# A change to a kernel

A Trainium2 kernel in Tile for eight cores. Each change is traced through the code before it is run; then its result is given, and at the end why.

## The inputs

From the reference program:

~~~python
D_MODEL = 1024
BATCH = 1
SEQ = 1024
DEPTH = 1
D_MIX = D_MODEL
D_A = D_MIX // 2
D_B = D_MIX - D_A
N_HEADS_A = 4
HEAD_DIM_A = D_A // N_HEADS_A
CHUNK = 128
N_GROUPS_B = 4
GROUP_DIM_B = D_B // N_GROUPS_B
D_IN = 3 * D_A + 2 * D_B
EPS = 1e-6
kernel_name = "hybrid_gmlp_fnet_encoder_layer"
_first_inputs = setup_float32
_narrow_inputs = setup_float32
_drawn_inputs = setup_float32
def setup_float32(seed: int = 0) -> dict:
    key = jax.random.key(0)
    ks = jax.random.split(key, 16)
    f32 = jnp.float32
    x = jax.random.normal(ks[0], (BATCH, SEQ, D_MODEL), f32)
    pre_g = 1.0 + 0.02 * jax.random.normal(ks[1], (DEPTH, D_MODEL), f32)
    post_g = 1.0 + 0.02 * jax.random.normal(ks[2], (DEPTH, D_MODEL), f32)
    w_in = jax.random.normal(ks[3], (DEPTH, D_MODEL, D_IN), f32) * D_MODEL ** -0.5
    ln_g = 1.0 + 0.02 * jax.random.normal(ks[4], (DEPTH, D_A), f32)
    ln_b = 0.02 * jax.random.normal(ks[5], (DEPTH, D_A), f32)
    w_s = jax.random.normal(ks[6], (DEPTH, N_HEADS_A, CHUNK, CHUNK), f32) * CHUNK ** -0.5
    b_s = 0.02 * jax.random.normal(ks[7], (DEPTH, N_HEADS_A, CHUNK), f32)
    w_f = jax.random.normal(ks[8], (DEPTH, N_GROUPS_B, GROUP_DIM_B, GROUP_DIM_B), f32) * GROUP_DIM_B ** -0.5
    b_f = 0.02 * jax.random.normal(ks[9], (DEPTH, N_GROUPS_B, GROUP_DIM_B), f32)
    w_out = jax.random.normal(ks[10], (DEPTH, D_MIX, D_MODEL), f32) * D_MIX ** -0.5
    return {"x": x, "pre_g": pre_g, "post_g": post_g, "w_in": w_in,
            "ln_g": ln_g, "ln_b": ln_b, "w_s": w_s, "b_s": b_s,
            "w_f": w_f, "b_f": b_f, "w_out": w_out}
def setup_float32(seed=0):
    import zlib
    import numpy as np
    out = dict(_first_inputs(seed))
    spreads = {}
    factors = {}
    for name, (base, spread) in spreads.items():
        noise = np.random.default_rng([zlib.crc32(name.encode()), seed]).standard_normal(out[name].shape)
        drawn = base * np.exp(spread * noise) if base else spread * noise
        out[name] = __import__('jax').numpy.asarray(drawn.astype(out[name].dtype))
    for name, factor in factors.items():
        out[name] = (out[name] * factor).astype(out[name].dtype)
    return out
def setup_float32(seed=0):
    out = dict(_narrow_inputs(seed))
    wider = {'post_g': 4.42, 'ln_g': 7.21, 'ln_b': 6.11, 'b_s': 6.78, 'b_f': 4.28}
    for name, times in wider.items():
        mean = out[name].mean()
        out[name] = (mean + times * (out[name] - mean)).astype(out[name].dtype)
    return out
def setup_float32(seed=0):
    import zlib
    import numpy as np
    out = dict(_drawn_inputs(seed))
    spreads = {}
    factors = {}
    for name, (base, spread) in spreads.items():
        noise = np.random.default_rng([zlib.crc32(name.encode()), seed]).standard_normal(out[name].shape)
        drawn = base * np.exp(spread * noise) if base else spread * noise
        out[name] = __import__('jax').numpy.asarray(drawn.astype(out[name].dtype))
    for name, factor in factors.items():
        out[name] = (out[name] * factor).astype(out[name].dtype)
    return out
def setup_inputs():
    return {k: jnp.asarray(v).astype(jnp.bfloat16) for k, v in setup_float32(0).items()}
~~~

## The kernel

This version passes the check below.

~~~python
import numpy as np
import ml_dtypes
import concourse.bass as bass
from concourse import mybir
from concourse.libnrt import PhysicalAddress, get_dma_mask_from_physical, logical_to_physical_core_id
BF = mybir.dt.bfloat16
F32 = mybir.dt.float32
ACT = mybir.ActivationFunctionType
ALU = mybir.AluOpType
ENG = mybir.EngineType
EPS = 1e-6
N = 1024
GROUP = [list(range(8))]
ARMS = 512
def input_shard_spec():
    half = (None, "core_a", None, None)
    return {
        "w_s": half,
        "w_f": half,
        "b_s": (None, "core_a", None),
        "b_f": (None, "core_a", None),
        "ln_g": (None, "core_a"),
        "ln_b": (None, "core_a"),
    }
def _tables():
    n = np.arange(N)
    seq = np.zeros((8, 128, 4, 258))
    low = np.zeros((8, 8, 258))
    for r in range(8):
        k = 128 * r + np.arange(129)
        ang = 2 * np.pi * ((n[:, None] * k[None, :]) % N) / N
        both = np.concatenate([np.cos(ang), np.sin(ang)], axis=1)
        for d in range(4):
            q = r ^ d
            seq[r, 1:, d] = both[q * 128 + 1:q * 128 + 128]
            low[r, d * 2] = (both[q * 128] + both[(7 - q) * 128]) / 2
            low[r, d * 2 + 1] = (both[q * 128] - both[(7 - q) * 128]) / 2
    d = np.arange(128)
    a2 = 2 * np.pi * ((d[:, None] * d[None, :]) % 128) / 128
    k = 1.0 / np.sqrt(N * 128.0)
    chan = np.concatenate([np.cos(a2) * k, -np.sin(a2) * k, np.eye(128)], axis=1)
    bf = ml_dtypes.bfloat16
    return seq.reshape(8 * 128, 4 * 258).astype(bf), low.reshape(64, 258).astype(bf), chan.astype(bf)
PIECES = [
    (0, 2, 3, 1),
    (0, 4, 5, 1),
    (0, 6, 7, 1),
    (0, 1, 4, 2),
    (0, 5, 8, 2),
    (1, 1, 4, 1),
    (1, 4, 7, 2),
    (1, 5, 8, 2),
]
EARLY = (2, 4)
def _core(arm, rank):
    logical = arm.logical - arm.logical % 8 + rank
    phys = logical_to_physical_core_id(logical, arm.node_id_4, trn_type="TRN2")
    pa = PhysicalAddress.from_phys(phys, node_id=arm.node_id_4)
    return pa, get_dma_mask_from_physical(arm.pa.phys, phys)
def kernel(tc, ins, outs):
    nc = tc.nc
    out = outs[0]
    seq_np, low_np, chan_np = _tables()
    seq_d = nc.inline_tensor(seq_np, name="seq_dft")
    low_d = nc.inline_tensor(low_np, name="low_dft")
    chan_d = nc.inline_tensor(chan_np, name="chan_dft")
    x_d = ins["x"][0]
    w_in = ins["w_in"][0]
    w_out = ins["w_out"][0]
    with (
        tc.sbuf_pool(name="sb", bufs=1) as sb,
        tc.psum_pool(name="ps", bufs=1) as ps,
    ):
        def S(shape, dt, name):
            return sb.tile(shape, dt, name=name)
        zall = S([128, 4, 512], BF, "zall")
        stall = S([128, 2, 2, 6], F32, "stall")
        yrecv = S([128, N], BF, "yrecv")
        oall = S([128, 8, N], BF, "oall")
        with (
            tc.collective(
                replica_groups=GROUP,
                shared_outs=[zall[:], stall[:], yrecv[:], oall[:]],
                sems=14,
            ) as cc,
            tc.manual_schedule(engines={ENG.PE, ENG.Activation, ENG.DVE, ENG.SP, ENG.Pool}),
        ):
            _body(tc, ins, out, cc, S, ps, seq_d, low_d, chan_d, x_d, w_in, w_out, zall, stall, yrecv, oall)
def _body(tc, ins, out, cc, S, ps, seq_d, low_d, chan_d, x_d, w_in, w_out, zall, stall, yrecv, oall):
    nc = tc.nc
    z_sem, st_sem, done, y_sems, o_sems = cc.sems[0], cc.sems[1], cc.sems[2], cc.sems[3:6], cc.sems[6:14]
    def send(rank_of, dst, src, sem, split=None, block=False):
        for arm in tc.SwitchCoreId([ENG.Pool], n=ARMS):
            me = arm.logical % 8
            transfers = []
            used = 0
            for t, (target, d) in enumerate(rank_of(me)):
                pa, mask = _core(arm, target)
                if split:
                    mask &= split[t]
                used |= mask
                piece = src(d) if callable(src) else src
                transfers.append(
                    bass.RemoteDMATransfer(
                        dma_engine_mask=mask,
                        srcs=[piece],
                        dsts=[bass.Dst(dst(d), rid=pa.rid, pnc=pa.pnc, write_sem=sem.sem)],
                        alu_op=bass.HOSTGEN_ALU_COPY,
                    )
                )
            cc.remote_dma_fused(transfers, local_sem=done)
            cc.wait_inc(done, bin(used).count("1"), acquire_for_writing=[piece], block_collective=block)
    ident = S([128, 128], BF, "ident")
    chan = S([128, 256], BF, "chan")
    vecs = S([12, 128], BF, "vecs")
    x = S([128, 2, N], BF, "x")
    wz = S([128, 8, 256], BF, "wz")
    wvu = S([128, 8, 2, 256], BF, "wvu")
    wg = S([128, 8, 2, 256], BF, "wg")
    ws = S([128, 2, 128], BF, "ws")
    wf = S([128, 2, 128], BF, "wf")
    lnb = S([1, 256], BF, "lnb")
    bs = S([1, 256], BF, "bs")
    seq = S([128, 4, 258], BF, "seq")
    low = S([128, 258], BF, "low")
    zlow = S([128, 256], BF, "zlow")
    wo = S([128, 4, N], BF, "wo")
    pog = S([128, N], BF, "pog")
    nc.scalar.dma_start(out=ident[:], in_=chan_d[:, 256:384])
    nc.scalar.dma_start(out=ws[:], in_=ins["w_s"][0].rearrange("h p q -> p h q"))
    nc.scalar.dma_start(out=vecs[0:8, :], in_=ins["pre_g"][0].rearrange("(j p) -> j p", p=128))
    nc.scalar.dma_start(out=lnb[:], in_=ins["ln_b"][0:1, :])
    nc.scalar.dma_start(out=bs[:], in_=ins["b_s"].rearrange("l h p -> l (h p)"))
    one = S([128, 128], BF, "one")
    mh = S([128, 2], F32, "mh")
    nc.vector.memset(mh[:], -0.5)
    nc.vector.memset(one[:], 1.0)
    junk = S([128, 2], BF, "junk")
    nc.scalar.activation(junk[:], mh[:], ACT.Gelu)
    sp_pid = nc.sync.partition_id()
    nc.sync.dma_start(out=x[:, 0, :], in_=x_d[bass.ds(896 - sp_pid * 128, 128), :])
    nc.sync.dma_start(out=x[:, 1, :], in_=x_d[bass.ds(sp_pid * 128, 128), :])
    sp_half = nc.sync.snap((sp_pid // 4) * 256)
    w4 = w_in.rearrange("(j p) (t e) -> p j t e", p=128, e=512)
    def load_w(dst, j, t):
        nc.sync.dma_start(out=dst, in_=w4[:, j:j + 4, t, bass.ds(sp_half, 256)])
    for j in (0, 4):
        load_w(wz[:, j:j + 4, :], j, 3)
    for j in (0, 4):
        load_w(wvu[:, j:j + 4, 1, :], j, 1)
        load_w(wvu[:, j:j + 4, 0, :], j, 0)
    for j in (0, 4):
        load_w(wg[:, j:j + 4, 0, :], j, 2)
        if j == 0:
            load_w(wg[:, j:j + 4, 1, :], j, 4)
    def bank(name):
        return ps.tile([128, 512], F32, name=name, tag="proj", bufs=4)
    def trbank(name):
        return ps.tile([128, 8, 128], BF, name=name, tag="tr", bufs=2)
    def ybank(c):
        return ps.tile([128, 512], F32, name="y_ps%d" % c, tag="y", bufs=2)
    sq = S([128, N], BF, "sq")
    ssx = S([128, 2], F32, "ssx")
    rst = S([128, 2], F32, "rst")
    hrst = S([128, 2], F32, "hrst")
    vt = S([128, 12], F32, "vt")
    hT = S([128, 2, 8, 128], BF, "hT")
    mirror = S([128, 128], BF, "mirror")
    zs = S([128, 2, 256], BF, "zs")
    warm = ybank(0)
    for _ in range(28):
        nc.tensor.matmul(warm[:, 0:128], one[:], one[:], start=True, stop=True)
    vt_ps = trbank("vt_ps")
    nc.tensor.transpose(vt_ps[:, 0, 0:8], vecs[0:8, :], ident[0:8, 0:8])
    nc.vector.tensor_copy(vt[:, 0:8], vt_ps[:, 0, 0:8])
    def square(i):
        nc.scalar.activation(sq[:], x[:, i, :], ACT.Square, scale=1.0 / 32, accum_out=ssx[:, i:i + 1])
    def x_half(i, j, tag, act=False):
        xt_ps = ps.tile([128, 8, 128], BF, name="xt_ps", tag=tag, bufs=2)
        for k in range(4):
            nc.tensor.transpose(xt_ps[:, k, :], x[:, i, (j + k) * 128:(j + k + 1) * 128], ident[:])
        if act:
            for k in range(j, j + 4):
                nc.scalar.activation(hT[:, i, k, :], xt_ps[:, k - j, :], ACT.Copy, scale=vt[:, k:k + 1])
        else:
            nc.vector.tensor_tensor(
                hT[:, i, j:j + 4, :], xt_ps[:, 0:4, :], vt[:, j:j + 4].unsqueeze(2).to_broadcast([128, 4, 128]), ALU.mult
            )
    wst = S([128, 2, 128], BF, "wst")
    mc = S([128, 3, 256], BF, "mc")
    rw = S([1, 256], BF, "rw")
    tb = S([128, 256], BF, "tb")
    def const_wst():
        t = ps.tile([128, 8, 128], BF, name="wst_ps", tag="y", bufs=2)
        for h in range(2):
            nc.tensor.transpose(t[:, h, :], ws[:, h, :], ident[:])
        nc.vector.tensor_copy(wst[:], t[:, 0:2, :])
    def const_vt():
        p = trbank("vt2_ps")
        nc.tensor.transpose(p[:, 0, 0:12], vecs[:], ident[0:12, 0:12])
        nc.vector.tensor_copy(vt[:, 8:12], p[:, 0, 8:12])
    def const_m():
        p = ybank(1)
        for i in range(2):
            nc.tensor.matmul(p[:, i * 256:(i + 1) * 256], chan[:, i * 128:(i + 1) * 128], wf[:].rearrange("p g e -> p (g e)"), start=True, stop=True)
        nc.scalar.copy(mc[:, 0:2, :].rearrange("p a b -> p (a b)"), p[:])
        nc.scalar.activation(mc[:, 2, :], p[:, 256:512], ACT.Copy, scale=-1.0)
    def const_rw():
        p = ybank(0)
        nc.tensor.matmul(p[0:1, 0:256], one[:, 0:1], wst[:].rearrange("p h q -> p (h q)"), start=True, stop=True)
        nc.scalar.copy(rw[:], p[0:1, 0:256])
    def const_tb():
        p = ybank(1)
        for h in range(2):
            sl = slice(h * 128, h * 128 + 128)
            nc.tensor.matmul(p[:, sl], lnb[:, sl], rw[:, sl], start=True, stop=False)
            nc.tensor.matmul(p[:, sl], one[0:1, 0:128], bs[:, sl], start=False, stop=True)
        nc.scalar.copy(tb[:], p[:, 0:256])
    z_ps = [bank("z_ps%d" % i) for i in range(2)]
    def z_half(i, j0):
        for j in range(j0, j0 + 4):
            nc.tensor.matmul(z_ps[i][:, 0:256], hT[:, i, j, :], wz[:, j, :], start=(j == 0), stop=(j == 7))
    nc.gpsimd.memset(low[:], 0.0)
    nc.gpsimd.memset(zlow[:], 0.0)
    nc.gpsimd.tensor_copy(mirror[:, 0:1], ident[:, 0:1])
    nc.gpsimd.tensor_copy(mirror[:, 1:128], ident[:, 127:0:-1])
    square(0)
    x_half(0, 0, "tr")
    x_half(0, 4, "tr")
    x_half(1, 4, "y", act=True)
    square(1)
    x_half(1, 0, "tr")
    z_half(0, 0)
    const_wst()
    nc.vector.tensor_scalar(rst[:], ssx[:], EPS, None, ALU.add)
    nc.gpsimd.tensor_tensor(rst[:], rst[:], mh[:], ALU.pow)
    z_half(0, 4)
    z_half(1, 0)
    z_half(1, 4)
    nc.vector.tensor_scalar(hrst[:], rst[:], 0.5, None, ALU.mult)
    for i in range(2):
        nc.scalar.activation(zs[:, i, :], z_ps[i][:, 0:256], ACT.Copy, scale=rst[:, i:i + 1])
    def fold():
        nc.tensor.matmul(z_ps[0][:, 256:512], mirror[:], zs[:, 0, :], start=True, stop=True)
        for t, op in enumerate((ALU.add, ALU.subtract)):
            nc.vector.tensor_tensor(zall[:, 0, t * 256:(t + 1) * 256], zs[:, 1, :], z_ps[0][:, 256:512], op)
        send(
            lambda me: [(me ^ d, d) for d in (1, 2, 3)],
            lambda d: zall[:, d, :],
            zall[:, 0, :],
            z_sem,
            split=[0x1F, 0x3E0, 0x7C00],
        )
        cc.wait_inc(z_sem, 15, acquire=[zall[:, 1:4, :]])
        nc.gpsimd.memset(wg[0:1, 4, 1, 0:1], 0.0)
        load_w(wg[:, 4:8, 1, :], 4, 4)
        nc.sync.dma_start(out=chan[:], in_=chan_d[:, 0:256])
        nc.sync.dma_start(out=wf[:], in_=ins["w_f"][0].rearrange("g c e -> c g e"))
        nc.sync.dma_start(out=vecs[8:10, :], in_=ins["ln_g"][0].rearrange("(j p) -> j p", p=128))
        nc.sync.dma_start(out=vecs[10:12, :], in_=ins["b_f"][0])
        nc.sync.dma_start(out=low[0:8, :], in_=low_d[bass.ds(sp_pid * 8, 8), :])
        nc.sync.dma_start(out=seq[:].rearrange("p j k -> p (j k)"), in_=seq_d[bass.ds(sp_pid * 128, 128), :])
        nc.sync.dma_start(out=zlow[0:8, :], in_=zall[0:1].rearrange("o d (t c) -> o (d t) c", t=2))
    def load_wo(j):
        nc.sync.dma_start(out=wo[:, j:j + 2, :], in_=w_out[bass.ds(sp_half + j * 256, 256), :].rearrange("(j p) e -> p j e", p=128))
    vu = S([128, 2, 512], BF, "vu")
    mv = S([128, 2, 2], F32, "mv")
    vr = S([128, 2], F32, "vr")
    vn = S([128, 2, 256], BF, "vn")
    th = S([128, 2, 512], BF, "th")
    sig = S([128, 2, 512], BF, "sig")
    sg = S([128, 2, 512], BF, "sg")
    us = S([128, 2, 256], BF, "us")
    sgT = S([128, 2, 256], BF, "sgT")
    mx = S([128, 2, 256], BF, "mx")
    aT = S([128, 2, 256], BF, "aT")
    bT = S([128, 2, 256], BF, "bT")
    def proj(banks, w, i, j0):
        for j in range(j0, j0 + 4):
            nc.tensor.matmul(banks[i][:], hT[:, i, j, :], w[:, j].rearrange("p t e -> p (t e)"), start=(j == 0), stop=(j == 7))
    vps = [bank("vu_ps%d" % i) for i in range(2)]
    for e in (256, 0):
        for i in range(2):
            for j in range(4):
                nc.tensor.matmul(vps[i][:, e:e + 256], hT[:, i, j, :], wvu[:, j, e // 256, :], start=(e > 0 and j == 0), stop=False)
            if e == 0 and i == 0:
                fold()
        if e:
            const_rw()
    const_tb()
    for i in range(2):
        proj(vps, wvu, i, 4)
        nc.scalar.activation(vu[:, i, :], vps[i][:], ACT.Gelu, scale=rst[:, i:i + 1])
        nc.vector.bn_stats(stall[:, i, 0, :], vu[:, i, 256:512])
    send(
        lambda me: [(7 - me, 0), (7 - me, 1)],
        lambda i: stall[:, 1 - i, 1, :],
        lambda i: stall[:, i, 0, :],
        st_sem,
        split=[0xFF, 0xFF00],
    )
    cc.wait_inc(st_sem, 8, acquire=[stall[:, :, 1, :]])
    nc.gpsimd.memset(wo[0:1, 0:3:2, 0:1], 0.0)
    load_wo(0)
    load_wo(2)
    nc.sync.dma_start(out=pog[:], in_=ins["post_g"][0:1, :].to_broadcast([128, N]))
    gps = [bank("g_ps0"), None]
    def act_gate(i):
        nc.scalar.activation(th[:, i, :], gps[i][:], ACT.Tanh, scale=hrst[:, i:i + 1])
    proj(gps, wg, 0, 0)
    for t in range(2):
        for j in range(4, 8):
            sl = slice(t * 256, t * 256 + 256)
            nc.tensor.matmul(gps[0][:, sl], hT[:, 0, j, :], wg[:, j, t, :], start=False, stop=(t == 1 and j == 7))
    act_gate(0)
    const_vt()
    const_m()
    def norm_v():
        for k in range(2):
            nc.vector.bn_aggr(mv[:, k, :], stall[:, k].rearrange("p a b -> p (a b)"))
        nc.vector.tensor_scalar(vr[:], mv[:, :, 1], EPS, None, ALU.add)
        nc.gpsimd.tensor_tensor(vr[:], vr[:], mh[:], ALU.pow)
    def scale_v():
        for k in range(2):
            nc.vector.tensor_scalar(vn[:, k, :], vu[:, k, 256:512], mv[:, k, 0:1], vr[:, k:k + 1], ALU.subtract, ALU.mult)
    def gate(i):
        nc.vector.tensor_scalar(sig[:, i, :], th[:, i, :], 1.0, hrst[:, i:i + 1], ALU.add, ALU.mult)
        nc.vector.tensor_tensor(sg[:, i, :], sig[:, i, :], gps[i][:], ALU.mult)
    def gate_u(i):
        nc.vector.tensor_tensor(us[:, i, :], sg[:, i, 0:256], vu[:, i, 0:256], ALU.mult)
    def gate_tr(i, part):
        t = trbank("gt_ps")
        for h in range(2):
            a = us[:, i, h * 128:(h + 1) * 128] if part == 0 else sg[:, i, 256 + h * 128:384 + h * 128]
            nc.tensor.transpose(t[:, h, :], a, ident[:])
        t = t[:, 0:2, :].rearrange("p a b -> p (a b)")
        if part:
            nc.scalar.copy(sgT[:, i, :], t)
        return t
    uv = S([128, 2, 258], BF, "uv")
    def dft(g):
        p = bank("uv_ps")
        for d in range(4):
            for t in range(2):
                sl = slice(t * 129, t * 129 + 129)
                lhs = zall[:, d, t * 256 + g * 128:t * 256 + g * 128 + 128]
                nc.tensor.matmul(p[:, sl], lhs, seq[:, d, sl], start=(d == 0 and t == 0), stop=False)
        nc.tensor.matmul(p[:, 0:258], zlow[:, g * 128:g * 128 + 128], low[:], start=False, stop=True)
        nc.scalar.copy(uv[:, g, :], p[:, 0:258])
    def mix(i, m):
        for h in range(2):
            nc.tensor.matmul(m[:, i * 256 + h * 128:i * 256 + h * 128 + 128], vn[:, i, h * 128:(h + 1) * 128], wst[:, h, :], start=True, stop=True)
    def chan_mix(i, p):
        for g in range(2):
            sl = slice(i * 256 + g * 128, i * 256 + g * 128 + 128)
            ml = slice(g * 128, g * 128 + 128)
            u = uv[:, g, 0:128] if i else uv[:, g, 128:0:-1]
            v = uv[:, g, 129:257] if i else uv[:, g, 257:129:-1]
            nc.tensor.matmul(p[:, sl], mc[:, 0, ml], u, start=True, stop=False)
            nc.tensor.matmul(p[:, sl], mc[:, 1 if i else 2, ml], v, start=False, stop=True)
    def mixed(i, m):
        for h in range(2):
            sl = slice(h * 128, h * 128 + 128)
            nc.vector.scalar_tensor_tensor(mx[:, i, sl], m[:, i * 256 + h * 128:i * 256 + h * 128 + 128], vt[:, 8 + h:9 + h], tb[:, sl], ALU.mult, ALU.add)
    def a_part(i, t):
        nc.vector.tensor_tensor(aT[:, i, :], mx[:, i, :], t, ALU.mult)
    def b_part(i, p):
        for g in range(2):
            sl = slice(g * 128, g * 128 + 128)
            nc.vector.scalar_tensor_tensor(bT[:, i, sl], p[:, i * 256 + g * 128:i * 256 + g * 128 + 128], vt[:, 10 + g:11 + g], sgT[:, i, sl], ALU.add, ALU.mult)
    def y_mm(i, y, sl, j, last):
        l = aT[:, i, j * 128:(j + 1) * 128] if j < 2 else bT[:, i, (j - 2) * 128:(j - 1) * 128]
        nc.tensor.matmul(y[:, 0:sl.stop - sl.start], l, wo[:, j, sl], start=(j == 0), stop=last)
    norm_v()
    gate(0)
    gate_u(0)
    scale_v()
    gps[1] = bank("g_ps1")
    proj(gps, wg, 1, 0)
    dft(0)
    dft(1)
    gate_tr(0, 1)
    t = gate_tr(0, 0)
    m = bank("mix_ps")
    mix(0, m)
    mix(1, m)
    mixed(0, m)
    a_part(0, t)
    mixed(1, m)
    proj(gps, wg, 1, 4)
    halves = [slice(0, 256), slice(256, 512)]
    for sl in halves:
        nc.scalar.activation(th[:, 1, sl], gps[1][:, sl], ACT.Tanh, scale=hrst[:, 1:2])
    for sl in halves:
        nc.scalar.activation(sig[:, 1, sl], th[:, 1, sl], ACT.Identity, scale=hrst[:, 1:2], bias=hrst[:, 1:2])
    p = bank("b_ps")
    chan_mix(0, p)
    chan_mix(1, p)
    b_part(0, p)
    for sl in halves:
        nc.vector.tensor_tensor(sg[:, 1, sl], sig[:, 1, sl], gps[1][:, sl], ALU.mult)
    gate_u(1)
    ysend = S([128, N], BF, "ysend")
    cols = [slice(0, 512), slice(512, 768), slice(768, 1024)]
    y0 = [ybank(0), ybank(1), bank("y_ps2")]
    def y_part(i, y, c):
        for j in range(4):
            y_mm(i, y[c], cols[c], j, i == 0 and j == 3)
    for c, sl in enumerate(cols):
        y_part(0, y0, c)
        nc.scalar.copy(ysend[:, sl], y0[c][:, 0:sl.stop - sl.start])
        send(lambda me: [(7 - me, 0)], lambda d: yrecv[:, sl], ysend[:, sl], y_sems[c], block=c == 2)
        if c == 1:
            gate_tr(1, 1)
            t = gate_tr(1, 0)
    a_part(1, t)
    b_part(1, p)
    for c, sl in enumerate(cols):
        cc.wait_inc(y_sems[c], 8, acquire=[yrecv[:, sl]])
    ssy = S([128, 4], F32, "ssy")
    yr = S([128, 1], F32, "yr")
    yg = S([128, N], BF, "yg")
    yn = S([128, N], BF, "yn")
    o = S([128, N], BF, "o")
    h = [slice(0, 512), slice(512, 1024)]
    h = [slice(0, 512), slice(512, 1024)]
    y1 = [bank("y1_ps%d" % c) for c in range(3)]
    pid = nc.partition_id(engines={ENG.SP, ENG.Activation})
    def receive(c):
        w = cols[c].stop - cols[c].start
        nc.tensor.matmul(y1[c][:, 0:w], ident[:], yrecv[:, cols[c]], start=False, stop=True)
        nc.scalar.activation(sq[:, cols[c]], y1[c][:, 0:w], ACT.Square, scale=1.0 / 32, accum_out=ssy[:, c:c + 1])
    def gain(c):
        nc.vector.tensor_tensor(yg[:, cols[c]], y1[c][:, 0:cols[c].stop - cols[c].start], pog[:, cols[c]], ALU.mult)
    y_part(1, y1, 0)
    y_part(1, y1, 1)
    receive(0)
    gain(0)
    receive(1)
    y_part(1, y1, 2)
    receive(2)
    nc.vector.tensor_tensor(ssy[:, 3:4], ssy[:, 0:1], ssy[:, 1:2], ALU.add)
    nc.vector.scalar_tensor_tensor(yr[:], ssy[:, 2:3], EPS, ssy[:, 3:4], ALU.add, ALU.add)
    nc.gpsimd.tensor_tensor(yr[:], yr[:], mh[:, 0:1], ALU.pow)
    gain(1)
    gain(2)
    nc.scalar.activation(yn[:, h[1]], yg[:, h[1]], ACT.Copy, scale=yr[:])
    for sl in (slice(0, 256), slice(256, 512)):
        nc.vector.scalar_tensor_tensor(o[:, sl], yg[:, sl], yr[:], x[:, 1, sl], ALU.mult, ALU.add)
    nc.vector.tensor_tensor(o[:, h[1]], yn[:, h[1]], x[:, 1, h[1]], ALU.add)
    rows = out[0].rearrange("(r p) e -> p r e", p=128)
    for arm in tc.SwitchCoreId([ENG.Pool], n=ARMS):
        me = arm.logical % 8
        if me:
            pa, mask = _core(arm, 0)
            parts = [slice(0, 256), slice(256, 512), h[1]] if me in EARLY else h
            for sl in parts:
                c = sl.start // 512
                sem = [s for s, (k, r0, r1, step) in zip(o_sems, PIECES) if k == c and me in range(r0, r1, step)][0]
                cc.remote_dma_fused(
                    [
                        bass.RemoteDMATransfer(
                            dma_engine_mask=mask,
                            srcs=[o[:, sl]],
                            dsts=[bass.Dst(oall[:, me, sl], rid=pa.rid, pnc=pa.pnc, write_sem=sem.sem)],
                            alu_op=bass.HOSTGEN_ALU_COPY,
                        )
                    ],
                    local_sem=done,
                )
                cc.wait_inc(done, bin(mask).count("1"), acquire_for_writing=[o[:, sl]], block_collective=sl is h[1])
        else:
            for sem, (c, r0, r1, step) in zip(o_sems, PIECES):
                inc = sum((16 if r < 4 else 8) * (2 if c == 0 and r in EARLY else 1) for r in range(r0, r1, step))
                cc.wait_inc(sem, inc, acquire=[oall[:, r, h[c]] for r in range(r0, r1, step)])
    with tc.If(pid == 0):
        nc.sync.dma_start(out=out[0, 0:128, :], in_=o[:])
        for c, r0, r1, step in PIECES:
            eng = nc.sync if r0 % 2 else nc.scalar
            eng.dma_start(out=rows[:, r0:r1:step, h[c]], in_=oall[:, r0:r1:step, h[c]])
~~~

## The check

Each version is built for the chip and then run in the instruction-level simulator with its race detector on. The run must end, and the outputs must be finite and agree with the reference within bounds. A version can fail by a data race, a semaphore race, a deadlock, NaN or inf, wrong values, a read of memory that it has not written, or a refusal by the build. The simulator fills memory that was never written with NaN and refuses most reads of bytes that still belong to an earlier tile. Tile gives a tile its slot at its first write; tiles of one tag take their slots in the order in which the code first writes them, while other ready work may be reordered; a deadlock over slots is found when the kernel is built.

## Change 1, to the kernel above

~~~diff
--- before.py
+++ after.py
@@ -74,19 +74,20 @@
         def S(shape, dt, name):
             return sb.tile(shape, dt, name=name)
         zall = S([128, 4, 512], BF, "zall")
+        zlow = S([128, 256], BF, "zlow")
         stall = S([128, 2, 2, 6], F32, "stall")
         yrecv = S([128, N], BF, "yrecv")
         oall = S([128, 8, N], BF, "oall")
         with (
             tc.collective(
                 replica_groups=GROUP,
-                shared_outs=[zall[:], stall[:], yrecv[:], oall[:]],
+                shared_outs=[zall[:], zlow[:], stall[:], yrecv[:], oall[:]],
                 sems=14,
             ) as cc,
             tc.manual_schedule(engines={ENG.PE, ENG.Activation, ENG.DVE, ENG.SP, ENG.Pool}),
         ):
-            _body(tc, ins, out, cc, S, ps, seq_d, low_d, chan_d, x_d, w_in, w_out, zall, stall, yrecv, oall)
-def _body(tc, ins, out, cc, S, ps, seq_d, low_d, chan_d, x_d, w_in, w_out, zall, stall, yrecv, oall):
+            _body(tc, ins, out, cc, S, ps, seq_d, low_d, chan_d, x_d, w_in, w_out, zall, zlow, stall, yrecv, oall)
+def _body(tc, ins, out, cc, S, ps, seq_d, low_d, chan_d, x_d, w_in, w_out, zall, zlow, stall, yrecv, oall):
     nc = tc.nc
     z_sem, st_sem, done, y_sems, o_sems = cc.sems[0], cc.sems[1], cc.sems[2], cc.sems[3:6], cc.sems[6:14]
     def send(rank_of, dst, src, sem, split=None, block=False):
@@ -119,18 +120,18 @@
     wg = S([128, 8, 2, 256], BF, "wg")
     ws = S([128, 2, 128], BF, "ws")
     wf = S([128, 2, 128], BF, "wf")
-    lnb = S([1, 256], BF, "lnb")
-    bs = S([1, 256], BF, "bs")
+    lnb = S([2, 256], BF, "lnb")
+    rwb = S([2, 256], BF, "rwb")
     seq = S([128, 4, 258], BF, "seq")
     low = S([128, 258], BF, "low")
-    zlow = S([128, 256], BF, "zlow")
     wo = S([128, 4, N], BF, "wo")
     pog = S([128, N], BF, "pog")
     nc.scalar.dma_start(out=ident[:], in_=chan_d[:, 256:384])
     nc.scalar.dma_start(out=ws[:], in_=ins["w_s"][0].rearrange("h p q -> p h q"))
     nc.scalar.dma_start(out=vecs[0:8, :], in_=ins["pre_g"][0].rearrange("(j p) -> j p", p=128))
-    nc.scalar.dma_start(out=lnb[:], in_=ins["ln_b"][0:1, :])
-    nc.scalar.dma_start(out=bs[:], in_=ins["b_s"].rearrange("l h p -> l (h p)"))
+    nc.vector.memset(lnb[:], 1.0)
+    nc.scalar.dma_start(out=lnb[0:1, :], in_=ins["ln_b"][0:1, :])
+    nc.scalar.dma_start(out=rwb[1:2, :], in_=ins["b_s"].rearrange("l h p -> l (h p)"))
     one = S([128, 128], BF, "one")
     mh = S([128, 2], F32, "mh")
     nc.vector.memset(mh[:], -0.5)
@@ -151,8 +152,10 @@
         load_w(wvu[:, j:j + 4, 0, :], j, 0)
     for j in (0, 4):
         load_w(wg[:, j:j + 4, 0, :], j, 2)
-        if j == 0:
-            load_w(wg[:, j:j + 4, 1, :], j, 4)
+        load_w(wg[:, j:j + 4, 1, :], j, 4)
+    nc.sync.dma_start(out=vecs[8:10, :], in_=ins["ln_g"][0].rearrange("(j p) -> j p", p=128))
+    nc.sync.dma_start(out=vecs[10:12, :], in_=ins["b_f"][0])
+    nc.sync.dma_start(out=low[0:8, :], in_=low_d[bass.ds(sp_pid * 8, 8), :])
     def bank(name):
         return ps.tile([128, 512], F32, name=name, tag="proj", bufs=4)
     def trbank(name):
@@ -188,7 +191,6 @@
             )
     wst = S([128, 2, 128], BF, "wst")
     mc = S([128, 3, 256], BF, "mc")
-    rw = S([1, 256], BF, "rw")
     tb = S([128, 256], BF, "tb")
     def const_wst():
         t = ps.tile([128, 8, 128], BF, name="wst_ps", tag="y", bufs=2)
@@ -208,14 +210,13 @@
     def const_rw():
         p = ybank(0)
         nc.tensor.matmul(p[0:1, 0:256], one[:, 0:1], wst[:].rearrange("p h q -> p (h q)"), start=True, stop=True)
-        nc.scalar.copy(rw[:], p[0:1, 0:256])
+        nc.vector.tensor_copy(rwb[0:1, :], p[0:1, 0:256])
     def const_tb():
         p = ybank(1)
         for h in range(2):
             sl = slice(h * 128, h * 128 + 128)
-            nc.tensor.matmul(p[:, sl], lnb[:, sl], rw[:, sl], start=True, stop=False)
-            nc.tensor.matmul(p[:, sl], one[0:1, 0:128], bs[:, sl], start=False, stop=True)
-        nc.scalar.copy(tb[:], p[:, 0:256])
+            nc.tensor.matmul(p[:, sl], lnb[:, sl], rwb[:, sl], start=True, stop=True)
+        return p
     z_ps = [bank("z_ps%d" % i) for i in range(2)]
     def z_half(i, j0):
         for j in range(j0, j0 + 4):
@@ -224,6 +225,9 @@
     nc.gpsimd.memset(zlow[:], 0.0)
     nc.gpsimd.tensor_copy(mirror[:, 0:1], ident[:, 0:1])
     nc.gpsimd.tensor_copy(mirror[:, 1:128], ident[:, 127:0:-1])
+    const_wst()
+    const_rw()
+    tb_ps = const_tb()
     square(0)
     x_half(0, 0, "tr")
     x_half(0, 4, "tr")
@@ -231,7 +235,7 @@
     square(1)
     x_half(1, 0, "tr")
     z_half(0, 0)
-    const_wst()
+    nc.scalar.copy(tb[:], tb_ps[:, 0:256])
     nc.vector.tensor_scalar(rst[:], ssx[:], EPS, None, ALU.add)
     nc.gpsimd.tensor_tensor(rst[:], rst[:], mh[:], ALU.pow)
     z_half(0, 4)
@@ -251,16 +255,19 @@
             z_sem,
             split=[0x1F, 0x3E0, 0x7C00],
         )
-        cc.wait_inc(z_sem, 15, acquire=[zall[:, 1:4, :]])
-        nc.gpsimd.memset(wg[0:1, 4, 1, 0:1], 0.0)
-        load_w(wg[:, 4:8, 1, :], 4, 4)
+        send(
+            lambda me: [(me ^ d, d * 2 + t) for d in (1, 2, 3) for t in range(2)],
+            lambda k: zlow[k:k + 1, :],
+            lambda k: zall[0:1, 0, (k % 2) * 256:(k % 2) * 256 + 256],
+            z_sem,
+            split=[3 << 2 * k for k in range(6)],
+        )
+        cc.wait_inc(z_sem, 27, acquire=[zall[:, 1:4, :], zlow[2:8, :]])
+        nc.gpsimd.memset(seq[0:1, 0, 0:1], 0.0)
+        nc.sync.dma_start(out=zlow[0:2, :], in_=zall[0:1, 0, :].rearrange("o (t c) -> o t c", t=2))
+        nc.sync.dma_start(out=seq[:].rearrange("p j k -> p (j k)"), in_=seq_d[bass.ds(sp_pid * 128, 128), :])
         nc.sync.dma_start(out=chan[:], in_=chan_d[:, 0:256])
         nc.sync.dma_start(out=wf[:], in_=ins["w_f"][0].rearrange("g c e -> c g e"))
-        nc.sync.dma_start(out=vecs[8:10, :], in_=ins["ln_g"][0].rearrange("(j p) -> j p", p=128))
-        nc.sync.dma_start(out=vecs[10:12, :], in_=ins["b_f"][0])
-        nc.sync.dma_start(out=low[0:8, :], in_=low_d[bass.ds(sp_pid * 8, 8), :])
-        nc.sync.dma_start(out=seq[:].rearrange("p j k -> p (j k)"), in_=seq_d[bass.ds(sp_pid * 128, 128), :])
-        nc.sync.dma_start(out=zlow[0:8, :], in_=zall[0:1].rearrange("o d (t c) -> o (d t) c", t=2))
     def load_wo(j):
         nc.sync.dma_start(out=wo[:, j:j + 2, :], in_=w_out[bass.ds(sp_half + j * 256, 256), :].rearrange("(j p) e -> p j e", p=128))
     vu = S([128, 2, 512], BF, "vu")
@@ -285,9 +292,6 @@
                 nc.tensor.matmul(vps[i][:, e:e + 256], hT[:, i, j, :], wvu[:, j, e // 256, :], start=(e > 0 and j == 0), stop=False)
             if e == 0 and i == 0:
                 fold()
-        if e:
-            const_rw()
-    const_tb()
     for i in range(2):
         proj(vps, wvu, i, 4)
         nc.scalar.activation(vu[:, i, :], vps[i][:], ACT.Gelu, scale=rst[:, i:i + 1])
@@ -313,8 +317,6 @@
             sl = slice(t * 256, t * 256 + 256)
             nc.tensor.matmul(gps[0][:, sl], hT[:, 0, j, :], wg[:, j, t, :], start=False, stop=(t == 1 and j == 7))
     act_gate(0)
-    const_vt()
-    const_m()
     def norm_v():
         for k in range(2):
             nc.vector.bn_aggr(mv[:, k, :], stall[:, k].rearrange("p a b -> p (a b)"))
@@ -371,43 +373,43 @@
     def y_mm(i, y, sl, j, last):
         l = aT[:, i, j * 128:(j + 1) * 128] if j < 2 else bT[:, i, (j - 2) * 128:(j - 1) * 128]
         nc.tensor.matmul(y[:, 0:sl.stop - sl.start], l, wo[:, j, sl], start=(j == 0), stop=last)
-    norm_v()
-    gate(0)
-    gate_u(0)
-    scale_v()
     gps[1] = bank("g_ps1")
     proj(gps, wg, 1, 0)
+    proj(gps, wg, 1, 4)
+    act_gate(1)
+    gate(0)
+    norm_v()
+    gate_u(0)
+    const_vt()
     dft(0)
     dft(1)
+    scale_v()
+    const_m()
     gate_tr(0, 1)
     t = gate_tr(0, 0)
     m = bank("mix_ps")
     mix(0, m)
     mix(1, m)
+    nc.vector.tensor_scalar(sig[:, 1, :], th[:, 1, :], 1.0, hrst[:, 1:2], ALU.add, ALU.mult)
     mixed(0, m)
     a_part(0, t)
-    mixed(1, m)
-    proj(gps, wg, 1, 4)
-    halves = [slice(0, 256), slice(256, 512)]
-    for sl in halves:
-        nc.scalar.activation(th[:, 1, sl], gps[1][:, sl], ACT.Tanh, scale=hrst[:, 1:2])
-    for sl in halves:
-        nc.scalar.activation(sig[:, 1, sl], th[:, 1, sl], ACT.Identity, scale=hrst[:, 1:2], bias=hrst[:, 1:2])
     p = bank("b_ps")
     chan_mix(0, p)
     chan_mix(1, p)
     b_part(0, p)
-    for sl in halves:
-        nc.vector.tensor_tensor(sg[:, 1, sl], sig[:, 1, sl], gps[1][:, sl], ALU.mult)
+    nc.vector.tensor_tensor(sg[:, 1, :], sig[:, 1, :], gps[1][:], ALU.mult)
     gate_u(1)
+    mixed(1, m)
     ysend = S([128, N], BF, "ysend")
     cols = [slice(0, 512), slice(512, 768), slice(768, 1024)]
     y0 = [ybank(0), ybank(1), bank("y_ps2")]
-    def y_part(i, y, c):
-        for j in range(4):
+    def y_part(i, y, c, js=range(4)):
+        for j in js:
             y_mm(i, y[c], cols[c], j, i == 0 and j == 3)
+    for c in range(3):
+        y_part(0, y0, c, (0, 1))
     for c, sl in enumerate(cols):
-        y_part(0, y0, c)
+        y_part(0, y0, c, (2, 3))
         nc.scalar.copy(ysend[:, sl], y0[c][:, 0:sl.stop - sl.start])
         send(lambda me: [(7 - me, 0)], lambda d: yrecv[:, sl], ysend[:, sl], y_sems[c], block=c == 2)
         if c == 1:
~~~

### Trace

1. The diff, in order.
 - `zlow` moves to the outer scope and joins `shared_outs`.
 - `lnb` becomes [2,256]. `bs` and `rw` become `rwb` [2,256], with a DVE memset of `lnb` and `b_s` loaded into row 1.
 - The `wg` load for j=4, t=4, the `vecs[8:12]` loads and the `low[0:8]` load move up to just after the early weight loads.
 - `const_rw` evacuates on DVE. `const_tb` becomes one K=2 matmul per head and returns its bank.
 - `const_wst`, `const_rw` and `const_tb` run before `square(0)` (tag "y"). `tb` is copied after `z_half(0, 0)`.
 - `fold` gains a second send into `zlow` rows 2..7. The wait becomes 27 and a `seq` memset gates the later loads.
 - The second-row gate, `const_vt`, `const_m`, `scale_v` and the y matmuls are reordered.

2. Bias fold. `lnb` row 0 is `ln_b` and row 1 is 1.0. `rwb` row 0 is the column sums of `wst` and row 1 is `b_s`. The K=2 product is `ln_b*rw + b_s`, equal to the two old matmuls. The memset of both rows precedes the DMA to row 0 in code, so the DMA lands last. DVE writes `rwb[0:1]` from partition 0, and the DMA writes row 1. Both rows have a writer before the matmul.

3. Do the "y" slots still turn over? With two buffers, the first writes are: `warm` 0, `wst_ps` 1, rw 0, tb 1, `x_half(1, 4, "y")` 0. The x half needs the rw bank freed by the DVE copy, which is queued ahead of the x-half copies. The tb bank is freed by `nc.scalar.copy(tb[:], tb_ps[:, 0:256])`; the next "y" tile is in `const_m`. PE needs `ws`, `b_s` and `ln_b`, all loaded by DMAs that wait at most on a DVE memset. No cycle shows.

4. Semaphore count of the second send. For d=1..3 and t=0,1 the keys are 2..7, targets `me ^ d`. The masks `3 << 2*k` for t=0..5 cover bits 0..11, two engines each. The passing wait of 15 is three masks of five bits, so targets inside a block of four have those bits available. Six transfers of two add 12, and 15+12=27 matches. `used` has 12 bits, matching the `done` wait. Key 2d+t lands in row 2d+t of the peer, whose own q for that row is `peer ^ d`, the sender. The indices agree with `low[r, d*2]`. Rows 0..1 come from the local DMA.

5. Is `zlow` safe as a remote target? `nc.gpsimd.memset(zlow[:], 0.0)` covers rows 2..7, inside the collective. A peer's send depends on that peer's own `zall`, and no printed wait links it to this core's memset. In the other shared outs the local writes and remote writes touch different regions. When a collective's ready signal goes out relative to this memset is not on the page, and the Trainium skill does not say. This stays a possible unordered overlap, resting on an unseen line. In time the memset is very early and the remote write comes after the whole z projection.

6. The moved `low` load. The new position is right after the `load_w` loop: `nc.sync.dma_start(out=low[0:8, :], in_=low_d[bass.ds(sp_pid * 8, 8), :])`. Which write to `low` is last? `nc.gpsimd.memset(low[:], 0.0)` still stands after `z_half`. The hunk at old 224 / new 225 opens with the `zlow` memset as context. The hunk before it ends at old 221 / new 222, so the two untouched lines between are the `z_half` matmul and the `low` memset, and the memset was not removed. In the old code the DMA sat inside `fold`, after the memset; now it is before it.

7. Tile tracks the write-after-write on `low`, so the Pool memset waits for the DMA and then clears all 128 partitions, rows 0..7 included. Does another line reload `low`? The old load in `fold` is deleted and no other write to `low` exists. `low` is therefore zero at `nc.tensor.matmul(p[:, 0:258], zlow[:, g * 128:g * 128 + 128], low[:], start=False, stop=True)`, on all cores and both g.

8. What is lost? `seq[r, 1:, d]` holds the table for folded rows 1..127, and its row 0 is zero. The `low` term carries the rows q*128 and (7-q)*128 through `low[r, d*2]` and `low[r, d*2+1]`. Over d=0..3 and the mirror that is eight sequence positions of 1024. With zero weights these positions drop out of the transform. Everything stays finite. The loss in `uv` is near sqrt(8/1024), about 9% rms. The B half supplies about half of the mixed vector, so the normalised branch shifts by roughly 6%, far above bf16 rounding.

9. Similar check on the other early loads: `vecs[8:10]` and `vecs[10:12]` have no later overwrite, and `const_vt` reads them after. The `wg` load for j=4 simply moves earlier, and its gating memset is gone. `memset(seq[0:1, 0, 0:1])` precedes the `seq` DMA, so that pair is in the right order.

10. Reordered tail. `gps[1]` takes its "proj" slot after z 0/1, vu 0/1 and g_ps0; z_ps[0] is freed by the fold adds. The uv, mix, b and y_ps2 banks follow, with releases ahead of them on ACT and DVE. For i=0, `sig` uses the existing `gate`; for i=1, `(th+1)*hrst` equals the former Identity form. `act_gate(1)` follows both projections. y0 opens three banks, and j=0,1 accumulates in each before j=2,3, without a second start in any bank. The `aT[0]` reads follow `a_part(0, t)`.

11. Weighing. The `zlow` overlap is possible but hangs on the unseen ready signal. The cleared `low` table holds on every schedule and follows from printed order alone, with a size that a bf16 comparison should reject. The forecast is finite wrong values, with a data race on `zlow` as the second candidate.

Verdict before the run: it gives wrong values (chance of passing: 4 in 100).

### Result

The version failed with a data race.

~~~text
concourse.bass_interp.WorkerRaceCondition: Worker process crashed during simulation: 1 (exit code 1), 2 (exit code 1), 3 (exit code 1), 5 (exit code 1), 7 (exit code 1), 8 (exit code 1)
Worker 1 raised bass_rust.RaceCondition: Multi-core race on zlow_101: prior op issued by core 0, current op issued by core 3 (detected on core 0)
WRITE(zlow_101) without proper synchronization with prior op WRITE(zlow_101) which is core 0 Pool instruction #6, but this WRITE is only synchronized with core 0 Pool instructions through #4.
Prior Instruction I-200 :  PL Memset wait:S[DMAHOSTGEN0_88]>=16 out=[dt.bfloat16@zlow_101_set:[[256, 128], [1, 256]]] mode=Const constant=0  layer=timed_kernel
Current Instruction I-1333 :  PL RemoteDMAHostgenTriggerAnt wait:S[monotonic_255]>=R[Pool_monotonic_255_cnt] out=[dt.bfloat16@zlow_101_set+512:[[256, 1], [1, 256]], dt.bfloat16@zlow_101_set+768:[[256, 1], [1, 256]], dt.bfloat16@zlow_101_set+1024:[[256, 1], [1, 256]], dt.bfloat16@zlow_101_set+1280:[[256, 1], [1, 256]], dt.bfloat16@zlow_101_set+1536:[[256, 1], [1, 256]], dt.bfloat16@zlow_101_set+1792:[[256, 1], [1, 256]]] in=[dt.bfloat16@zall_100_set:[[2048, 1], [1, 256]], dt.bfloat16@zall_100_set+256:[[2048, 1], [1, 256]], dt.bfloat16@zall_100_set:[[2048, 1], [1, 256]], dt.bfloat16@zall_100_set [cut]
Prior Instruction Traceback:
File "kernel.py", line 89, in kernel
~~~

## Trying a fix

Step 5 named it: core 3's `I-1333` writes `zlow_101`, ordered after core 0's Pool #4, not memset `I-200`, #6. Step 7's cleared `low` was hidden. Reading eight rows of each makes both memsets needless; moving the `zlow` memset alone would leave step 7's fault.

~~~diff
--- before.py
+++ after.py
@@ -222,6 +222,4 @@
         for j in range(j0, j0 + 4):
             nc.tensor.matmul(z_ps[i][:, 0:256], hT[:, i, j, :], wz[:, j, :], start=(j == 0), stop=(j == 7))
-    nc.gpsimd.memset(low[:], 0.0)
-    nc.gpsimd.memset(zlow[:], 0.0)
     nc.gpsimd.tensor_copy(mirror[:, 0:1], ident[:, 0:1])
     nc.gpsimd.tensor_copy(mirror[:, 1:128], ident[:, 127:0:-1])
@@ -348,5 +346,5 @@
                 lhs = zall[:, d, t * 256 + g * 128:t * 256 + g * 128 + 128]
                 nc.tensor.matmul(p[:, sl], lhs, seq[:, d, sl], start=(d == 0 and t == 0), stop=False)
-        nc.tensor.matmul(p[:, 0:258], zlow[:, g * 128:g * 128 + 128], low[:], start=False, stop=True)
+        nc.tensor.matmul(p[:, 0:258], zlow[0:8, g * 128:g * 128 + 128], low[0:8, :], start=False, stop=True)
         nc.scalar.copy(uv[:, g, :], p[:, 0:258])
     def mix(i, m):
~~~

No local write touches `zlow` rows 2 to 7 any more, and `low[0:8]` keeps its table. The matmul contracts exactly the eight written rows, and the dropped rows only added zeros. Rows 0 and 1 come from the local DMA, and the count of 27 covers the rest. The remaining risk is a fault of the two-engine, one-row transfers or of the reordered tail that the race hid. Both look sound in the code, so a pass is likely. Chance of passing: 86 in 100.

The patched version passed the check.

The run confirms that the race is gone and that the outputs agree with the reference; the patched version was not run on a chip. The patch cures both faults and gives up no part of the change, only the zero padding of rows 8 to 127. No run tested the `low` part alone. Another possible place to mend was a clear of `zlow` before `tc.collective`, with the `low` memset moved ahead of its load.

## Why change 1 failed

The message supplies the deciding rule: a peer's write must be ordered after the owner's earlier write to the same bytes. In the starting kernel `zlow` was private, and Tile ordered its memset and its local DMA.

The second fault has its own rule: a clear written after a load is kept after it and erases what it loaded. In the starting kernel, the memset of `low` stood ahead of the load in `fold`.

On a chip, nothing printed shows core 3's send, issued after its fold, overtaking core 0's memset, but no line orders the two there either.

The trace in hindsight. Step 5 found the right pair but closed it as "a possible unordered overlap, resting on an unseen line", and step 11 ranked it second. The moment of the ready signal was indeed not printed, but the printed code gave reason to rank this pair first: `zlow` is the only shared output in which a local write covers bytes that a peer also writes, the memset sits inside the collective, and no line connects it to another core's send. The detector judges ordering, so "In time the memset is very early" could not close it. That phrase was also unchecked: by steps 6 and 7 the `low` memset just ahead on Pool waits for a DMA queued behind the weight loads.

Steps 6 to 8 hold as a second fault, about 8.8% rms in the transform; its effect on the outputs was not run. The race stopped the run before any output comparison.

To carry over. When a buffer becomes a shared destination for peers' writes, check that every local initialisation of the bytes they write is ordered before their sends, or remove it where nothing needs what it clears. A local clear inside the collective with no edge to the peers' sends is a race, however early it seems to run. When a load moves up, check that no clear of the same rows now follows it.
